# A change to a kernel

A Trainium2 kernel in raw Bass. Each change is traced through the code before it is run; then its result is given, and at the end why.

## The inputs

From the reference program:

~~~python
D_MODEL = 1024
BATCH = 1
SEQ = 256
DEPTH = 1
N_HEADS = 8
HEAD_DIM = 64
ATTN_WIDTH = N_HEADS * HEAD_DIM
ATTN_SCALE = HEAD_DIM ** -0.5
IDX_HEADS = 8
IDX_DIM = 64
IDX_SCALE = (IDX_HEADS ** -0.5) * (IDX_DIM ** -0.5)
TOPK_MAX = 256
Q_BLOCK = 128
CONV_CH = 512
CONV_WIDTH = 31
N_BRANCH = 2
N_BUCKETS = 32
MAX_DISTANCE = 128
N_EXPERTS = 32
TOP_K_EXPERTS = 4
D_EXPERT = 1024
SWIGLU_LIMIT = 7.0
SWIGLU_ALPHA = 1.702
PLE_DIM = 256
LN_EPS = 1e-5
DEEPNORM_ALPHA = (2 * DEPTH) ** 0.25
DEEPNORM_BETA = (8 * DEPTH) ** -0.25
IN_SPLITS = [ATTN_WIDTH, ATTN_WIDTH, ATTN_WIDTH, IDX_HEADS * IDX_DIM, IDX_DIM, IDX_HEADS,
             2 * CONV_CH, D_MODEL, D_MODEL]
IN_COLS = sum(IN_SPLITS)
kernel_name = "hybrid_dsa_conformer_moe_block"
_drawn_inputs = setup_inputs
def setup_inputs(seed: int = 0) -> dict:
    key = jax.random.key(seed)
    ks = jax.random.split(key, 26)
    f32 = jnp.float32
    def nrm(k, shape, fan_in, scale=1.0):
        return jax.random.normal(k, shape, f32) * (scale * fan_in ** -0.5)
    def small(k, shape, s=0.02):
        return jax.random.normal(k, shape, f32) * s
    L = DEPTH
    return {
        "x": jax.random.normal(ks[0], (BATCH, SEQ, D_MODEL), f32),
        "p": jax.random.normal(ks[1], (DEPTH, BATCH, SEQ, PLE_DIM), f32),
        "w_in": nrm(ks[2], (L, D_MODEL, IN_COLS), D_MODEL),
        "b_in": small(ks[3], (L, IN_COLS)),
        "w_o_attn": nrm(ks[4], (L, ATTN_WIDTH, D_MODEL), ATTN_WIDTH),
        "w_dw": nrm(ks[5], (L, CONV_WIDTH, CONV_CH), CONV_WIDTH),
        "b_dw": small(ks[6], (L, CONV_CH)),
        "conv_ln_g": 1.0 + small(ks[7], (L, CONV_CH)),
        "conv_ln_b": small(ks[8], (L, CONV_CH)),
        "w_o_conv": nrm(ks[9], (L, CONV_CH, D_MODEL), CONV_CH),
        "w_out": nrm(ks[10], (L, D_MODEL, D_MODEL), D_MODEL, DEEPNORM_BETA),
        "ln1_g": 1.0 + small(ks[11], (L, D_MODEL)),
        "ln1_b": small(ks[12], (L, D_MODEL)),
        "w_router": nrm(ks[13], (L, D_MODEL, N_EXPERTS), D_MODEL),
        "b_router": small(ks[14], (L, N_EXPERTS), 0.01),
        "w_gate_up": nrm(ks[15], (L, N_EXPERTS, D_MODEL, 2 * D_EXPERT), D_MODEL),
        "b_gate_up": small(ks[16], (L, N_EXPERTS, 2 * D_EXPERT)),
        "w_down": nrm(ks[17], (L, N_EXPERTS, D_EXPERT, D_MODEL), D_EXPERT, DEEPNORM_BETA),
        "b_down": small(ks[18], (L, N_EXPERTS, D_MODEL)),
        "w_ple_gate": nrm(ks[19], (L, D_MODEL, D_MODEL), D_MODEL),
        "w_ple_proj": nrm(ks[20], (L, PLE_DIM, D_MODEL), PLE_DIM, DEEPNORM_BETA),
        "ln2_g": 1.0 + small(ks[21], (L, D_MODEL)),
        "ln2_b": small(ks[22], (L, D_MODEL)),
        "rel_bias": small(ks[23], (N_BUCKETS, N_HEADS), 0.5),
    }
def setup_inputs(seed=0):
    import zlib
    import numpy as np
    out = dict(_drawn_inputs(seed))
    spreads = {}
    factors = {'b_dw': 3.281,
     'conv_ln_g': 4.217,
     'conv_ln_b': 4.547,
     'b_router': 3.382,
     'b_gate_up': 8.0,
     'b_down': 6.627,
     'ln2_g': 2.748,
     'ln2_b': 2.828}
    for name, (base, spread) in spreads.items():
        noise = np.random.default_rng([zlib.crc32(name.encode()), seed]).standard_normal(out[name].shape)
        drawn = base * np.exp(spread * noise) if base else spread * noise
        out[name] = __import__('jax').numpy.asarray(drawn.astype(out[name].dtype))
    for name, factor in factors.items():
        out[name] = (out[name] * factor).astype(out[name].dtype)
    return out
~~~

## The kernel

This version passes the check below. Parts that the changes do not touch are left out, as marked.

~~~python
import concourse.bass as bass
from concourse import mybir
from contextlib import ExitStack
import math
import numpy as np
D, S, P = 1024, 256, 128
NT = S // P
KD = D // P
H, HD = 8, 64
TOPK = min(256, S // 4)
IDX_SCALE = (8 ** -0.5) * (64 ** -0.5)
CW, CC = 31, 512
# ... lines 13 to 15 left out
NE, TOPE = 32, 4
# ... lines 17 to 21 left out
ALPHA = 2 ** 0.25
# ... lines 23 to 35 left out
PAIR = 2 * SLOT
FRONT = ([("in", QI0, 256), ("in", QI0 + 256, 256), ("in", KI0, 72)]
# ... lines 38 to 44 left out
CPE = 6
# ... lines 46 to 57 left out
    def up(self, k=1):
        self.n += k
        return self.n
def program(nc, x, xT, pT, w_in, bT, bki, b_in, w_oa, w_oc, w_out, dwT, convT, ln1T, ln1g, ln1b, w_r, b_r,
# ... lines 62 to 65 left out
    with ctx:
# ... lines 67 to 71 left out
        bank = [ctx.enter_context(nc.psum_tensor(f"bank{i}", [P, 512], F32)) for i in range(8)]
        def view(at, n):
            return arena[:, at:at + n]
        x1 = view(0, 2048).rearrange("p (t d) -> p t d", t=NT)
        x_sb = x1
        SC = 2048
        U = CW - 1 + S
        u_sb = view(SC, 4 * U).rearrange("p (a t) -> p a t", a=4)
        ch_pair = view(SC, 512).rearrange("p (a t) -> p a t", a=2)
        ch_sum = view(SC + 512, 256)
        score = view(SC + 1144, 384)
        rest = view(SC + 1528, 384)
        amask = view(SC + 1912, 384)
        relu = view(SC + 2296, 768).rearrange("p (b s) -> p b s", b=2)
        pT_h = view(SC + 2296, 768).rearrange("p (b s) -> p b s", b=2)
        std = view(SC + 1144, 256)
        warm = view(SC + 3072, 256)
        res = x_sb
        resT = view(SC, 2048).rearrange("p (k t) -> p k t", k=KD)
        lng1, lnb1 = view(SC + 2048, 1024), view(SC + 3072, 1024)
        XT = view(SC, 1024).rearrange("p (k q c) -> p k q c", k=KD, q=2)
        ysb = view(SC + 1024, 512)
        h_gate, h_up, sg = (view(SC + 2048 + 512 * j, 512) for j in range(3))
        G2 = view(SC + 3584, 512).rearrange("p (q t) -> p q t", q=2)
        gt, up, act = h_gate, h_up, h_gate
        h_gate_b, h_up_b = view(SC + 1536, 512), ysb
# ... lines 98 to 101 left out
        wpp = view(SC + 4096, 2048).rearrange("p (k d) -> p k d", k=2)
        pge = view(SC + 2048, 2048).rearrange("p (t d) -> p t d", t=NT)
# ... lines 104 to 130 left out
        ident, upper, ones = view(o, P), view(o + 2 * P, P), view(o + 3 * P, P)
# ... lines 132 to 144 left out
        mv = view(o + 353, 4).rearrange("p (t h) -> p t h", t=NT)
# ... lines 146 to 149 left out
        NEP = NE + 2
        mask = view(o + 392, NT * NEP).rearrange("p (t e) -> p t e", t=NT)
        gate = view(o + 460, NT * NEP).rearrange("p (t e) -> p t e", t=NT)
        slot1 = view(o + 528, NT * NEP).rearrange("p (t e) -> p t e", t=NT)
        rl = view(o + 596, NT * NE).rearrange("p (t e) -> p t e", t=NT)
        br = view(o + 660, NE)
        bgu = view(o + 692, NE * 16).rearrange("p (e f) -> p e f", e=NE)
        selg = view(o + 1204, 512).rearrange("p (q t h c) -> p q t h c", q=2, t=NT, h=2)
        need = view(o + 1716, 1)[0:MORE, :]
        pass_c = view(o + 1717, 2)[0:MORE, :]
        above, expert_no = pass_c[:, 0:1], pass_c[:, 1:2]
# ... lines 161 to 166 stand in the diff
        sel = sb("sel", [P, 4 * CAP])[:, :].rearrange("p (t q c) -> p t q c", t=NT, q=2)
        ln1_col = sb("ln1_col", [P, 2 * KD])
        route_sum = sb("route_sum", [P, 2 * NE])
        route_bias = view(EX + 20224, KD * NE).rearrange("p (k e) -> p k e", k=KD)
        picked = sb("picked", [P, NT, NE])
        more = sb("more", [1, LIST + 1], I32)
        wide = sb("wide", [1, NE], I32)
        total = [[bank[2 * t + n] for n in range(2)] for t in range(NT)]
        gate_sum, up_sum, gate_turned, up_turned = bank[4], bank[5], bank[6], bank[7]
        e_in = [sem(f"expert_slot{i}_in") for i in range(ES)]
        more_out = sem("more_out")
# ... lines 178 to 201 left out
        ple_in, pple_done, pple_out = sem("ple_in"), sem("pple_done"), sem("pple_out")
# ... lines 203 to 229 left out
        d_done = sem("d_done")
        rows_out = sem("rows_out")
        slot_moved = sem("slot_moved")
        comb_done = sem("comb_done")
        h_ready = sem("h_ready")
        hT_done, hT_out, pg_done, pge_ready = sem("hT_done"), sem("hT_out"), sem("pg_done"), sem("pge_ready")
        var2, std2, t_chain, out_ready, out_done = (
            sem("var2"), sem("std2"), sem("t_chain"), sem("out_ready"), sem("out_done"))
# ... lines 238 to 246 left out
        def front_used(i):
            what, c0, n = FRONT[i]
            if c0 == KI0:
                return wi_done, 1
            if c0 in (V0, V0 + 256) and what == "in":
                return v_done, 2 + 2 * (c0 > V0)
            if what == "in":
                return tile_done, 2 * sum(w == "in" and b != KI0 and not V0 <= b < QI0 for w, b, _ in FRONT[:i + 1])
            if what == "out":
                return mix_done, 2 + c0 // 256
# ... lines 257 to 259 left out
        NG = NE * CPE + 1
        NMP = NG + 2
# ... lines 262 to 276 left out
        def slot_of(n, size=PAIR):
            return view(RING + PAIR * (((NF - NS + 1) // 2 % (NS // 2) + slot_no[n]) % ES), size)
# ... lines 279 to 286 left out
        def load_pair(sp, n, e, c, piece=None):
            if n == LAST:
                to = slot_of(n).rearrange("p (r d) -> p r d", r=2)
# ... lines 290 to 294 left out
            if n == NG - 1:
                for half, done in enumerate((e_in[slot_no[n]], last_down_in)):
                    at = slice(half * SLOT, (half + 1) * SLOT)
                    sp.dma_start(slot_of(n)[:, at], pair_source(e, c)[:, at]).then_inc(done, 16)
                return
            if piece is not None:
                size = PAIR // PIECES[n]
                at = slice(piece * size, (piece + 1) * size)
                sp.dma_start(slot_of(n)[:, at], pair_source(e, c)[:, at]).then_inc(e_in[slot_no[n]], 16)
                return
            if n in JOINED:
                sp.dma_start(slot_of(n, 2 * PAIR), rows_of_two(e, c)).then_inc(e_in[slot_no[n]], 16)
                return
            sp.dma_start(slot_of(n), pair_source(e, c)).then_inc(e_in[slot_no[n]], 16)
        def pair_read(n):
            e, c = divmod(n - (1 if n > PP else 0), CPE)
            if c == 3:
                return gu_done, 2 * e + 2
            if c == CPE - 1:
                return d_done, 3 * e + 2
            return chunk_used, e * (CPE - 2) + (c + 1 if c < 4 else c)
        lng2, lnb2 = slot_of(NG - 2)[:, 0:D], slot_of(NG - 2)[:, D:2 * D]
        pple = slot_of(PP)[:, 0:2 * D].rearrange("p (t d) -> p t d", t=NT)
        h_sb = slot_of(NG - 1)[:, 0:2 * D].rearrange("p (t d) -> p t d", t=NT)
        hT = slot_of(NG - 1)[:, 2 * D:4 * D].rearrange("p (k t) -> p k t", k=KD)
        def by_rows(a, r):
# ... lines 321 to 336 stand in the diff
                    mm = pe.matmul(bank[b + k // 4][:, (k % 4) * P:(k % 4 + 1) * P], x1[:, t, k * P:(k + 1) * P],
                                   sel[:, t, :, :], start=(t == 0), stop=(t == NT - 1))
                if k % 4 == 3:
                    mm.then_inc(gath_done, 1)
        def first_gather(pe, t, ks):
            for k in ks:
                if t == 1 and k % 4 == 0:
                    pe.wait_ge(x1_ready, 3 + k // 4)
                mm = pe.matmul(bank[2 - 2 * t + k // 4][:, (k % 4) * P:(k % 4 + 1) * P], x1[:, t, k * P:(k + 1) * P],
                               sel[:, t, :, :], start=True, stop=True)
                if k % 4 == 3:
                    mm.then_inc((gath_first, gath_done)[t], 1)
        def turn_gates(pe, of, to=up_turned):
            for t in range(NT):
                mm = pe.transpose(to[:, t * P:(t + 1) * P], of[:, t].rearrange("p h c -> p (h c)"), ident)
            return mm
        def product(pe, to, rows, w, first, last):
            for half in range(2):
                mm = pe.matmul(to[half * CAP:(half + 1) * CAP, :], rows, w[:, half * 512:(half + 1) * 512],
                               start=first, stop=last)
            return mm
        def turn(pe, rows, to):
            for j in range(4):
                mm = pe.transpose(to[:, j * P:(j + 1) * P], rows[:, j * P:(j + 1) * P], ident)
# ... lines 361 to 364 left out
        def combine(pe, q, first=False, last=False, done=None, rows=ysb, ts=range(NT)):
            for t in ts:
                for n in range(2):
                    a = n * CAP
                    mm = pe.matmul(total[t][n][:, :], G2[a:a + CAP, q, t * P:(t + 1) * P], rows[a:a + CAP, :],
# ... lines 370 to 378 left out
        def swiglu(v, e, b, of_gate, of_up, gt, up, to, two, n=None):
# ... lines 380 to 388 left out
            for j in range(2):
                at = slice(256 * j, 256 * j + 256)
# ... lines 391 to 409 left out
        def sigmoid(a, e, b, two):
            r = e * 2 + b
            a.wait_ge(sig_in, r + 1)
            a.activation(sg, h_gate_b if b else gt, ACT.Sigmoid, scale=SW_ALPHA).then_inc(sig_out, 1 if two else 2)
# ... lines 414 to 446 left out
        def xt_out(a, n, b0=4):
            for b in range(2):
                a.wait_ge(gath_done, (n - 1) * 2 + (b + 1))
                a.activation(XT[:, 4 * b:4 * b + 4, :, :], bank[b0 + b][:, :].rearrange("p (k q c) -> p k q c", k=4, q=2),
                             ACT.Identity).then_inc(xt_half if b == 0 else xt_ready, 1)
# ... lines 452 to 455 left out
        with nc.Block() as block:
            @block.sync
            def _(sp):
                what, c0, n = FRONT[0]
                for quarter in range(4):
                    sp.dma_start(w_view(0)[:, 2 * quarter:2 * quarter + 2, :],
                                 src[what][2 * quarter * P:(2 * quarter + 2) * P, c0:c0 + n].rearrange("(k p) c -> p k c", p=P)
# ... lines 463 to 468 left out
                for i, (what, c0, n) in enumerate(FRONT):
# ... lines 470 to 476 left out
                    sp.dma_start(w_view(i), src[what][:, c0:c0 + n].rearrange("(k p) c -> p k c", p=P)
# ... lines 478 to 495 left out
                for n in range(2):
                    sp.dma_start(ysb[n * CAP:n * CAP + NE, :], b_dn[:, n * 512:(n + 1) * 512]).then_inc(bias_rows, 16)
                pieces = Tally()
                for n in range(ES, NG):
# ... lines 500 to 512 left out
                for m in range(2):
                    n = NG + m
                    sp.wait_ge(*pair_read(last_in[n]))
                    sp.dma_start(slot_of(n), w_pg[m * 512:(m + 1) * 512, :].rearrange("(p r) d -> p (r d)", r=4)
                                 ).then_inc(e_in[slot_no[n]], 16)
                sp.wait_ge(*pair_read(NG - 2))
# ... lines 519 to 522 left out
                with sp.If(n_more > 0):
                    with sp.Fori(0, n_more) as r:
                        e = sp.value_load(more[0:1, bass.ds(r, 1)], min_val=0, max_val=NE - 1)
                        sp.wait_ge(d_done, r * 3 + (3 * NE - 1))
                        for c in range(CPE):
                            load_pair(sp, NMP + c, e, c)
                for n in range(2 * NT):
                    t, at = n // 2, slice((n % 2) * 512, (n % 2 + 1) * 512)
                    sp.wait_ge(out_ready, n + 1)
                    sp.dma_start(out[t * P:(t + 1) * P, at], pge[:, t, at]).then_inc(out_done, 16)
                sp.wait_ge(out_done, 16 * 2 * NT)
            @block.gpsimd
            def _(g):
                n = Tally()
                g.memset(ident, 0.0).then_inc(pool_chain, 1)
# ... lines 538 to 549 left out
                g.affine_select(out=ident, in_=ident, compare_op=ALU.not_equal, fill=1.0, base=0,
# ... lines 551 to 570 left out
                g.memset(ysb, 0.0).then_inc(zeroed, 1)
            @block.tensor
            def _(pe):
# ... lines 574 to 612 left out
                for t in range(NT):
                    mm = pe.transpose(bank[7][:, t * 8:t * 8 + 8], wiT_at(t)[64:72, :], ident[64:72, 64:72])
# ... lines 615 to 663 left out
                def turn_probs(h):
                    if h >= 2:
                        pe.wait_ge(pt_out, h - 1)
                    for j, at in enumerate((0, P, 2 * P)):
                        mm = pe.transpose(bank[4 + h % 2][:, j * P:(j + 1) * P], logit[:, h, at:at + P], ident)
                    mm.then_inc(pt_done, 1)
                def times_values(g):
                    pe.wait_ge(pt_out, g + 2)
                    for lo, t, first, last in ((0, 0, True, True), (P, 0, True, False), (S, 1, False, True)):
                        for h in (g, g + 1):
                            a, to = (h % 2) * 64, slice(min(lo, P), min(lo, P) + P)
# ... lines 675 to 712 left out
                def mix(t, j, ks=range(KD)):
                    for k in ks:
# ... lines 715 to 722 left out
                def turn_res(t, j):
# ... lines 724 to 726 left out
                    for k in range(2):
                        mm = pe.transpose(turn_bank(t, j)[:, k * P:(k + 1) * P],
                                          res[:, t, (2 * j + k) * P:(2 * j + k + 1) * P], ident)
                    mm.then_inc(rt_done, 1)
                def route(t, ks):
                    for k in ks:
# ... lines 733 to 754 left out
                def keep_clock(n):
                    for _ in range(n):
                        pe.matmul(bank[0][:, 0:S], ident, lnb1[:, 0:S], start=True, stop=True)
# ... lines 758 to 781 left out
                for _ in range(1):
                    pe.matmul(bank[7][:, 0:S], ident, lnb1[:, 0:S], start=True, stop=True)
# ... lines 784 to 795 left out
                def pair(n):
                    i, count = arrival[n]
                    pe.wait_ge(e_in[i], count)
                    return slot_of(n)
                def use_gate_up(e, q, weights, wait_xt=False, ends=False):
                    def part(k, g, w):
                        return product(pe, (gate_sum, up_sum)[g], XT[:, k, q, :], w[:, g * 1024:(g + 1) * 1024],
                                       k == 0, k == KD - 1)
                    for k in range(KD - 2):
# ... lines 805 to 813 left out
                        at = slice(k % 2 * SLOT, (k % 2 + 1) * SLOT)
                        mm = part(k, 0, w[:, at])
                        if wait_xt and k < 2:
                            mm.then_inc(piece_used, 1)
                        mm = part(k, 1, w[:, at])
# ... lines 819 to 827 left out
                    for g in range(2):
                        if g and ends:
                            pe.wait_ge(last_up_in[0], 16)
                        part(KD - 2, g, w[:, 0:SLOT])
# ... lines 832 to 834 left out
                        part(KD - 1, g, w[:, SLOT:PAIR]).then_inc(gu_done, 1)
                def turn_sums(e, j):
                    rows, to = ((h_gate, gate_turned), (h_up, up_turned))[j]
# ... lines 838 to 842 left out
                    elif e:
                        pe.wait_ge(rows_out, 2 * e)
# ... lines 845 to 847 left out
                def first_round(e, q, weights, ks):
                    for k in ks:
# ... lines 850 to 852 left out
                        for g, to in enumerate((gate_sum, up_sum)):
                            product(pe, to, XT[:, k, q, :], w[:, g * 1024:(g + 1) * 1024], k == 0, False)
                def use_gate_up_twice(e, q, weights, ahead):
                    for k in range(KD):
# ... lines 857 to 862 left out
                        for g, to in enumerate((gate_turned, up_turned)):
# ... lines 864 to 866 left out
                        if k >= ahead:
                            for g, to in enumerate((gate_sum, up_sum)):
# ... lines 869 to 875 left out
                def use_down(e, weights, begins=False, ends=False):
                    pe.wait_ge(sig_in, e * 2 + 2)
                    for i in range(2):
                        w = weights(4 + i)
                        for r in range(4):
# ... lines 881 to 884 left out
                            mm = product(pe, gate_turned, down_rows(act, i, r), w[:, r * 1024:(r + 1) * 1024],
# ... lines 886 to 890 left out
                    mm.then_inc(d_done, 3)
                def use_down_twice(e, weights):
# ... lines 893 to 895 left out
                    for i in range(2):
# ... lines 897 to 899 left out
                        first, second = (act, up_sum), (act_b, gate_turned)
                        for a, to in ((first, second), (second, first))[i]:
                            if i == 0 and to is gate_turned:
                                pe.wait_ge(t_read, 2 * e + 2)
                                pe.wait_ge(act_ready, 4 * e + 4)
                            for r in range(4):
                                mm = product(pe, to, down_rows(a, i, r), w[:, r * 1024:(r + 1) * 1024],
                                             (i, r) == (0, 0), (i, r) == (1, 3))
                                if e == 0 and r == 1 and to is (gate_turned, up_sum)[i]:
                                    mm.then_inc(piece_used, 1)
                            if i == 1:
                                mm.then_inc(d_done, 1)
                        if i == 0:
                            mm.then_inc(chunk_used, 1)
                def rows_of(e, q, last=False, done=None):
                    pe.wait_ge(rows_out, e * 2 + 2)
# ... lines 916 to 925 left out
                def turn_bias(to):
                    pe.wait_ge(bias_gates, 1)
                    for t in range(NT):
                        mm = pe.transpose(to[:, t * P:(t + 1) * P], gate_rows[:, t, :], ident)
                    mm.then_inc(bias_turned, 1)
                def embed(e):
# ... lines 932 to 934 left out
                    for j, to in enumerate((gate_sum, up_sum)):
# ... lines 936 to 941 left out
                def embedded(e):
                    if e > PP_E and e % 2 == 1:
                        pe.wait_ge(pple_out, 2 * ((e - PP_E) // 2 + 1))
                def one_round(e):
                    q = e % 2
                    weights = lambda c: pair(load_no(e, c))
# ... lines 948 to 956 left out
                    else:
                        pe.wait_ge(rows_out, 2 * e)
# ... lines 959 to 971 left out
                def two_rounds(e):
                    q = e % 2
                    weights = lambda c: pair(load_no(e, c))
# ... lines 975 to 980 left out
                    if e == 0:
# ... lines 982 to 984 left out
                        turn_bias(gate_turned)
                        pe.wait_ge(xt_ready, 1)
                    first_round(e, q, weights, range(2))
                    if e:
                        pe.wait_ge(rows_out, 2 * e)
# ... lines 990 to 992 left out
                    for k in range(KD):
                        for t in range(NT):
                            mm = pe.matmul(gate_turned[:, k * CAP:(k + 1) * CAP], x1[:, t, k * P:(k + 1) * P],
# ... lines 996 to 1002 left out
                    for j, (rows, to) in enumerate(((h_gate, gate_sum), (h_up, up_sum))):
# ... lines 1004 to 1006 left out
                    for j, (rows, to) in enumerate(((h_gate_b, gate_turned), (h_up_b, up_turned))):
# ... lines 1008 to 1011 left out
                    for t in range(NT):
                        mm = pe.transpose(gate_sum[:, t * P:(t + 1) * P],
                                          selg[:, q, t].rearrange("p h c -> p (h c)"), ident)
# ... lines 1015 to 1019 left out
                    pe.wait_ge(rows_out, 2 * e + 1)
                    pe.wait_ge(h_out, 6 * e + 6)
                    combine(pe, 1 - q, rows=rows_b).then_inc(d_done, 1)
                    if q == 0:
                        turn_gates(pe, selg[:, 1]).then_inc(sgt_done, 1)
                    pe.wait_ge(rows_out, 2 * e + 2)
                    if e in (PP_E, PP_E + 2):
                        embed(e)
                for e in range(NE):
                    if e % 2 == 0:
                        if e:
                            pe.wait_ge(xt_ready, e // 2 + 1)
                            pe.wait_ge(selg_ready, e // 2 + 1)
                    pe.br_ne(flag, 0, f"pe_two_rounds{e}", f"pe_one_round{e}")
                    nc.switch_bb(f"pe_one_round{e}", parent=top)
                    one_round(e)
                    pe.br(f"pe_rounds_done{e}")
                    nc.switch_bb(f"pe_rounds_done{e}", parent=top)
                pe.br_ne(flag, 0, "pe_more", "pe_no_more")
                nc.switch_bb("pe_no_more", parent=top)
# ... lines 1040 to 1062 stand in the diff
                    two_rounds(e)
                    pe.br(f"pe_rounds_done{e}")
                nc.switch_bb("pe_more", parent=top)
                n_more = pe.value_load(more[0:1, LIST:LIST + 1], min_val=0, max_val=LIST)
                rows_of(NE - 1, 1)
                with pe.Fori(0, n_more) as r:
                    e = r + NE
                    def weights(c):
                        n = NMP + c
                        i, count = arrival[n]
                        pe.wait_ge(e_in[i], r * 16 + count)
                        return slot_of(n)
# ... lines 1075 to 1080 left out
                    for j, (rows, to) in enumerate(((h_gate, gate_turned), (h_up, up_turned))):
# ... lines 1082 to 1087 left out
                for t in range(NT):
                    for n in range(2):
                        pe.matmul(total[t][n][:, :], ident, gate[:, 0, NE:NE + 1].to_broadcast([P, 512]),
                                  start=False, stop=True).then_inc(comb_done, 1)
# ... lines 1092 to 1094 left out
            def _(a):
# ... lines 1096 to 1119 left out
                for j in range(2):
                    evac(qiT[:, j, TOPK:S], ACT.Identity, bT_sb[:, j:j + 1], lo=TOPK)
# ... lines 1122 to 1125 left out
                a.activation(tab_sb, bank[7][:, 0:S + P], ACT.Identity).then_inc(tab_ready, 1)
# ... lines 1127 to 1129 left out
                for j in range(2, 4):
                    evac(qiT[:, j, TOPK:S], ACT.Identity, bT_sb[:, j:j + 1], lo=TOPK)
                a.wait_ge(wi_done, 1)
                for t in range(NT):
                    a.activation(wiT_at(t)[64:72, :], bank[6][64:72, t * P:(t + 1) * P], ACT.Identity).then_inc(wiT_out, 1)
                for half in range(2):
                    a.activation(kiT[half * 64:half * 64 + 64, :], bank[6][0:64, 0:S], ACT.Identity,
                                 bias=bki_sb[half * 64:half * 64 + 64, :]).then_inc(ki_out, 1)
                a.wait_ge(bq_ready, 1)
                for j in range(2):
                    evac(qT[:, j, :], ACT.Identity, bq[:, j:j + 1], 0.125)
# ... lines 1141 to 1150 left out
                for j in range(2, 4):
                    evac(qT[:, j, :], ACT.Identity, bq[:, j:j + 1], 0.125)
                for j in range(4):
                    evac(kT[:, j, :], ACT.Identity, bT_sb[:, 8 + j:9 + j])
                def conv_pair(c):
                    for j in range(2):
                        evac(cy[:, 2 * c + j, :], ACT.Identity, bT_sb[:, 12 + 2 * c + j:13 + 2 * c + j])
                    for j in range(2):
                        evac(cg[:, 2 * c + j, :], ACT.Sigmoid, bT_sb[:, 16 + 2 * c + j:17 + 2 * c + j])
                conv_pair(0)
                a.wait_ge(max_ready, 2)
                for h in range(H):
                    for t, (lo, n) in enumerate(((0, P), (P, S))):
# ... lines 1164 to 1166 left out
                for j in range(8):
                    evac(sga[:, j, :], ACT.Sigmoid, bT_sb[:, 20 + j:21 + j])
                for g in range(0, H, 2):
                    for h in (g, g + 1):
# ... lines 1171 to 1173 left out
                        a.activation(pT_h[:, h % 2, :], bank[4 + h % 2][:, 0:3 * P], ACT.Identity).then_inc(pt_out, 1)
                    for j in (g, g + 1):
                        evac(sgc[:, j, :], ACT.Sigmoid, bT_sb[:, 28 + j:29 + j])
                    a.wait_ge(pv_done, g + 2)
                    a.activation(attnT[:, g // 2, :], bank[6][:, 0:S], ACT.Identity).then_inc(attn_out, 1)
# ... lines 1179 to 1181 left out
                a.activation(cg, cy, ACT.Sigmoid).then_inc(csig_ready, 1)
# ... lines 1183 to 1185 left out
                def root(t):
                    a.wait_ge(var1, t + 1)
                    a.activation(rstd[:, t:t + 1], mv[:, t, 1:2], ACT.Sqrt, bias=epsc).then_inc(std1, 1)
                def turned(t, j):
                    a.wait_ge(rt_done, 4 * t + j + 1)
                    a.activation(resT[:, 2 * j:2 * j + 2, t * P:(t + 1) * P],
                                 turn_bank(t, j)[:, 0:2 * P].rearrange("p (k t) -> p k t", k=2), ACT.Identity
                                 ).then_inc(rt_out, 1)
                root(0)
                for t in range(NT):
                    for j in range(4):
                        turned(t, j)
# ... lines 1198 to 1200 left out
                for b in range(2):
                    a.wait_ge(gath_first, b + 1)
                    a.activation(XT[:, 4 * b:4 * b + 4, :, :],
                                 bank[2 + b][:, :].rearrange("p (k q c) -> p k q c", k=4, q=2), ACT.Identity
                                 ).then_inc(xt_first, 1)
                a.activation(ssum[:, 0, 0:1], epsc, ACT.Sigmoid)
                top = nc.cur_bb
                flag = a.alloc_register("act_two_rounds")
                def gates_out(e, q, of):
                    a.wait_ge(sgt_done, e + 1)
                    a.activation(G2[:, q, :], of[:, 0:S], ACT.Identity).then_inc(g2_out, 1)
                def sums_out(e):
                    for j, (rows, of) in enumerate(((h_gate, gate_sum), (h_up, up_sum))):
                        a.wait_ge(gu_done, e * 2 + (1 + j))
                        a.activation(rows.rearrange("p (r m) -> p r m", r=4), in_rows(of[:, :], 4), ACT.Identity).then_inc(h_out, 2 + 2 * j)
                def rows_from(of, to):
                    a.activation(ysb, of[:, :], ACT.Identity).then_inc(rows_out, to)
# ... lines 1218 to 1220 left out
                def bias_out(of):
                    a.wait_ge(bias_turned, 1)
                    a.activation(G2[:, 1, :], of[:, 0:S], ACT.Identity).then_inc(bias_ready, 1)
                def embedded(e):
                    if e in (PP_E, PP_E + 2):
                        t = (e - PP_E) // 2
                        for j, of in enumerate((gate_sum, up_sum)):
                            a.wait_ge(pple_done, 2 * t + j + 1)
                            a.activation(pple[:, t, j * 512:(j + 1) * 512], of[:, :], ACT.Identity).then_inc(pple_out, 1)
                def one_round(e):
                    if e % 2 == 0:
                        gates_out(e, 0, up_turned)
                    if e == 0:
                        bias_out(up_turned)
                    sums_out(e)
                    read_flag(a, flag, e + 1)
                    sigmoid(a, e, 0, False)
                    if e % 2 == 0:
                        gates_out(e + 1, 1, up_sum)
# ... lines 1240 to 1246 stand in the diff
                        gates_out(e, 0, up_turned)
                    if e == 0:
                        bias_out(gate_turned)
                    a.wait_ge(t_done, 7 * e + 1)
                    a.activation(XT_b, gate_turned[:, :].rearrange("p (k c) -> p k c", k=KD), ACT.Identity
                                 ).then_inc(h_out, 1)
                    for j, (rows, of) in enumerate(((h_gate, gate_sum), (h_up, up_sum))):
                        a.wait_ge(gu_done, 2 * e + 1 + j)
                        a.activation(rows.rearrange("p (r m) -> p r m", r=4), in_rows(of[:, :], 4), ACT.Identity).then_inc(h_out, 1)
                    read_flag(a, flag, e + 1)
                    a.activation(h_gate_b.rearrange("p (r m) -> p r m", r=4), in_rows(gate_turned[:, :], 4), ACT.Identity).then_inc(h_out, 1)
                    sigmoid(a, e, 0, True)
                    a.wait_ge(t_done, 7 * e + 4)
                    a.activation(h_up_b.rearrange("p (r m) -> p r m", r=4), in_rows(up_turned[:, :], 4), ACT.Identity).then_inc(h_out, 1)
                    a.wait_ge(t_done, 7 * e + 7)
                    a.activation(G2[:, 1 - q, :], gate_sum[:, 0:S], ACT.Identity).then_inc(h_out, 1)
                    next_gathered(e)
                    sigmoid(a, e, 1, True)
                    a.wait_ge(d_done, 3 * e + 1)
                    a.activation(rows_b, gate_turned[:, :], ACT.Identity).then_inc(rows_out, 1)
                    a.wait_ge(d_done, 3 * e + 2)
                    rows_from(up_sum, 1)
# ... lines 1269 to 1280 left out
                with a.Fori(0, n_more) as r:
# ... lines 1282 to 1284 left out
                    sums_out(e)
                    sigmoid(a, e, 0, False)
                    a.wait_ge(d_done, e * 3 + 3)
                    rows_from(gate_turned, 2)
                a.br("act_last")
                nc.switch_bb("act_experts", parent=top)
                for e in range(NE):
                    a.br_ne(flag, 0, f"act_two_rounds{e}", f"act_one_round{e}")
                    nc.switch_bb(f"act_one_round{e}", parent=top)
                    one_round(e)
                    a.br(f"act_rounds_done{e}")
# ... lines 1296 to 1309 stand in the diff
            def _(v):
                c = Tally()
                nc.vector.memset(warm, 0.0).then_inc(warm_ready, 1)
                nc.vector.memset(qiT[:, :, 0:TOPK], 0.0).then_inc(no_index, 1)
                nc.vector.memset(amask[0:TOPK, 0:P], 0.0).then_inc(no_index, 1)
                v.wait_ge(relb_in, 32)
                nc.vector.tensor_copy(relb_copies.rearrange("b (c h) -> b c h", h=H),
                                      relb_sb[:, :].unsqueeze(1).to_broadcast([NB, NC, H])).then_inc(relb_copied, 1)
                v.wait_ge(small_in, 16 * 4)
                nc.vector.tensor_scalar(bq, bT_sb[:, 4:8], 0.125, None, ALU.mult).then_inc(bq_ready, 1)
                v.wait_ge(wi_done, 2)
# ... lines 1321 to 1325 left out
                for h in range(H):
                    v.wait_ge(relu_out, h + 1)
                    for t, (lo, n) in enumerate(((0, P), (P, S))):
# ... lines 1329 to 1338 left out
                for r in range(TOPK // 8):
                    for t, (lo, n) in enumerate(((0, P), (P, S))):
# ... lines 1341 to 1378 left out
                for t, (lo, n) in enumerate(((0, P), (P, S))):
# ... lines 1380 to 1383 left out
                for half in range(2):
                    at = slice(2 * half, 2 * half + 2)
                    v.wait_ge(tile_out, 16 + 4 * half)
                    nc.vector.tensor_tensor(u_sb[:, at, CW - 1:U], cy[:, at, :], cg[:, at, :], ALU.mult).then_inc(v_chain, 1)
                    v.wait_ge(v_chain, c.up())
                    for a in (2 * half, 2 * half + 1):
# ... lines 1390 to 1393 left out
                    with v.Fori(0, (CW - 1) // TAPS) as i:
                        for k in range(TAPS):
                            j = i * TAPS + (k + 1)
                            for a in (2 * half, 2 * half + 1):
# ... lines 1398 to 1402 left out
                    if half == 0:
# ... lines 1404 to 1406 left out
                        for t, (lo, n) in enumerate(((0, P), (P, S))):
# ... lines 1408 to 1457 left out
                def residual(t, j):
                    at = slice(j * 256, (j + 1) * 256)
                    v.wait_ge(mix_done, 1 if t == 0 else 2 + j)
                    nc.vector.scalar_tensor_tensor(res[:, t, at], x_sb[:, t, at], ALPHA, mix_bank(t, j),
                                                   ALU.mult, ALU.add).then_inc(res_ready, 1)
                    v.wait_ge(res_ready, 4 * t + j + 1)
                    nc.vector.bn_stats(stats4[:, t, j, :], res[:, t, at]).then_inc(v_chain, 1)
                    c.up()
                def moments(t):
                    v.wait_ge(v_chain, c.n)
                    nc.vector.bn_aggr(mv[:, t, :], stats4[:, t, :, :]).then_inc(var1, 1)
                    v.wait_ge(var1, t + 1)
                    v.wait_ge(ln_in, 32)
                def scale(t, j):
                    at = slice(j * 512, (j + 1) * 512)
                    v.wait_ge(rt_done, 4 * t + 2 * j + 2)
                    nc.vector.scalar_tensor_tensor(x1[:, t, at], res[:, t, at], mv[:, t, 0:1], lng1[:, at],
# ... lines 1475 to 1480 left out
                def shift(t, j):
                    at = slice(j * 512, (j + 1) * 512)
                    v.wait_ge(v_chain, c.n)
                    nc.vector.scalar_tensor_tensor(x1[:, t, at], x1[:, t, at], rstd[:, t:t + 1], lnb1[:, at],
                                                   ALU.mult, ALU.add).then_inc(x1_ready, 1)
                def pick(t):
                    v.wait_ge(rl_done, t + 1)
                    nc.vector.scalar_tensor_tensor(rl[:, t, :], route_sum[:, 0:NE], mv[:, t, 0:1], bank[t][:, 0:NE],
# ... lines 1489 to 1571 left out
                flag = v.alloc_register("dve_two_rounds")
                def next_pair(e, turned, n):
                    if e % 2 == 1 and e < NE - 1:
                        v.wait_ge(turned, n)
                        select(v, e + 1, e // 2 + 2)
                def list_out():
                    v.wait_ge(list_done, 1)
                    nc.vector.tensor_copy(more[:, :], bank[6][0:1, 3 * NE:3 * NE + LIST + 1]).then_inc(more_out, 1)
                def one_round(e):
                    next_pair(e, sgt_done, e + 1)
                    if e == 0:
# ... lines 1583 to 1588 stand in the diff
                    select_second(v, e, e % 2)
                    read_flag(v, flag, e + 1)
                    swiglu(v, e, 0, gate_sum, up_sum, gt, up, act, True)
                    next_pair(e, t_done, 7 * e + 7)
                    swiglu(v, e, 1, gate_turned, up_turned, h_gate_b, h_up_b, act_b, True)
                v.wait_ge(wide_ready, 1)
                read_flag(v, flag, 0)
                v.br("dve_experts")
                for e in range(NE):
                    nc.switch_bb(f"dve_two_rounds{e}", parent=top)
                    two_rounds(e)
# ... lines 1600 to 1602 left out
                with v.Fori(0, n_more) as r:
# ... lines 1604 to 1607 left out
                                            None, ALU.subtract).then_inc(slot_moved, 1)
                    v.wait_ge(slot_moved, r + 1)
                    select(v, e, r + (NE // 2 + 1))
                    swiglu(v, e, 0, gate_turned, up_turned, gt, up, act, False, r + NE)
                v.br("dve_last")
                nc.switch_bb("dve_experts", parent=top)
                for e in range(NE):
                    v.br_ne(flag, 0, f"dve_two_rounds{e}", f"dve_one_round{e}")
                    nc.switch_bb(f"dve_one_round{e}", parent=top)
                    one_round(e)
                    v.br(f"dve_rounds_done{e}")
# ... lines 1619 to 1649 stand in the diff
                        at = slice(j * 512, (j + 1) * 512)
                        nc.vector.scalar_tensor_tensor(pge[:, t, at], pge[:, t, at], mv[:, t, 0:1], lng2[:, at],
                                                       ALU.subtract, ALU.mult).then_inc(t_chain, 1)
                        if j == 0:
                            v.wait_ge(std2, t + 1)
                            nc.vector.reciprocal(rstd[:, t:t + 1], rstd[:, t:t + 1]).then_inc(t_chain, 1)
                            c.up()
                        v.wait_ge(t_chain, c.up())
                        nc.vector.scalar_tensor_tensor(pge[:, t, at], pge[:, t, at], rstd[:, t:t + 1], lnb2[:, at],
                                                       ALU.mult, ALU.add).then_inc(out_ready, 1)
_INS = ["x", "xT", "pT", "w_in", "bT", "bki", "b_in", "w_oa", "w_oc", "w_out", "dwT", "convT", "ln1T", "ln1g", "ln1b", "w_r",
        "b_r", "w_gu", "bguT", "w_dn", "b_dn", "w_pg", "w_pp", "ln2g", "ln2b", "relb", "onehot", "passes"]
def kernel(x, p, w_in, b_in, w_o_attn, w_dw, b_dw, conv_ln_g, conv_ln_b, w_o_conv, w_out, ln1_g, ln1_b,
# ... lines 1663 to 1669 left out
    def by_rows(a):
        a = _np.asarray(a)
        return a.reshape(a.shape[0], 2, P, 4).swapaxes(2, 3).reshape(a.shape)
# ... lines 1673 to 1676 left out
    placed = [b[c:c + n] for c, n in ((QI0, 512), (Q0, 512), (K0, 512), (CA0, 512), (CG0, 512), (GA0, D), (GC0, D))]
    given = {
        "x": by_rows(x[0]), "xT": _np.asarray(x[0]).T, "pT": _np.asarray(p[0, 0]).T, "w_in": w_in[0],
        "bT": _np.concatenate([rows(a) for a in placed], axis=1),
        "bki": _np.concatenate([b[KI0:WI0], b[KI0:WI0]])[:, None], "b_in": b,
        "w_oa": w_o_attn[0], "w_oc": w_o_conv[0], "w_out": by_rows(w_out[0]),
# ... lines 1683 to 1685 left out
        "ln1g": by_rows(ln1_g)[0], "ln1b": by_rows(ln1_b)[0], "w_r": turned_rows(w_router[0]), "b_r": b_router[0],
# ... lines 1687 to 1697 left out
    out = nc.dram_tensor("out_0", (S, D), _mybir.dt.float32, kind="ExternalOutput").ap()
# ... lines 1699 to 1701 left out
    return r.results[0]["out_0"].reshape(1, S, D)
~~~

## The check

Each version is built for the chip and then run in the instruction-level simulator with its race detector on. The run must end, and the outputs must be finite and agree with the reference within bounds. A version can fail by a data race, a semaphore race, a deadlock, NaN or inf, wrong values, a read of memory that it has not written, or a refusal by the build. The simulator fills memory that was never written with NaN and refuses most reads of bytes that still belong to an earlier tile.

## Change 1, to the kernel above

~~~diff
--- before.py
+++ after.py
@@ -161,6 +161,7 @@
         place = view(o + 1719, LIST)[0:MORE, :]
         iota_c = view(o + 1735, WIDE)
         stats4 = view(o + 1895, 48).rearrange("p (t a b) -> p t a b", t=NT, a=4)
+        stats2 = (stats4[:, 0], view(SC, 48).rearrange("p (a b) -> p a b", a=8))
         assert o + 1943 + 512 <= 31575 + NS * SLOT
         relb_sb = sb("relb_sb", [NB, H])
         wr_sb = sb("wr_sb", [P, KD, NE])
@@ -321,16 +322,19 @@
             return a.rearrange("p (r m) -> p m r", r=r)
         def in_rows(a, r):
             return a.rearrange("p (m r) -> p r m", r=r)
-        def pg_view(k, j):
-            return slot_of(NG + k // 4)[:, (k % 4) * D + j * 256:(k % 4) * D + (j + 1) * 256]
+        H_PARTS = ((0, 0, 2), (0, 2, 2), (0, 4, 4), (1, 0, 4), (1, 4, 4))
+        PG_PARTS = (((0, 256), (256, 256), (512, 256), (768, 256)),
+                    ((0, 256), (256, 256), (512, 256), (768, 128), (896, 128)))
+        def pg_view(k):
+            return slot_of(NG + k // 4)[:, (k % 4) * D:(k % 4 + 1) * D]
         def mix_bank(t, j):
             if t == 0:
                 return bank[4 + j // 2][:, (j % 2) * 256:(j % 2) * 256 + 256]
             return bank[(6, 7, 2, 3)[j]][:, 0:256]
         def turn_bank(t, j):
             return bank[((0, 1, 4, 5), (4, 5, 4, 5))[t][j]]
-        def gate_bank(t, j):
-            return bank[4 * t + j][:, 0:256]
+        def gate_bank(t, part):
+            return bank[(4 * t + part, 3)[part == 4]]
         def gather(pe, b=4, ks=range(KD)):
             for k in ks:
                 for t in range(NT):
@@ -1040,23 +1044,40 @@
                 rows_of(NE - 1, 1, True, comb_done)
                 pe.br("pe_last")
                 nc.switch_bb("pe_last", parent=top)
-                for t in range(NT):
-                    for n in range(2):
-                        pe.wait_ge(h_ready, 2 * t + n + 1)
-                        for k in range(4 * n, 4 * n + 4):
-                            mm = pe.transpose(bank[4 + 2 * t + n][:, (k % 4) * P:(k % 4 + 1) * P],
-                                              h_sb[:, t, k * P:(k + 1) * P], ident)
-                        mm.then_inc(hT_done, 1)
-                for t in range(NT):
-                    pe.wait_ge(hT_out, 2 * t + 2)
-                    for j, ks in ((0, range(4)), (1, range(4)), (0, range(4, KD)), (1, range(4, KD)), (2, range(KD)), (3, range(KD))):
-                        for k in ks:
-                            if t == 0 and j == 0 and k % 4 == 0:
-                                pair(NG + k // 4)
-                            mm = pe.matmul(gate_bank(t, j), hT[:, k, t * P:(t + 1) * P], pg_view(k, j),
-                                           start=(k == 0), stop=(k == KD - 1))
-                        if k == KD - 1:
-                            mm.then_inc(pg_done, 1)
+                def turn_h(i):
+                    t, k0, n = H_PARTS[i]
+                    pe.wait_ge(h_ready, i + 1)
+                    for k in range(k0, k0 + n):
+                        mm = pe.transpose(bank[4 + 2 * t + k // 4][:, (k % 4) * P:(k % 4 + 1) * P],
+                                          h_sb[:, t, k * P:(k + 1) * P], ident)
+                    mm.then_inc(hT_done, 1)
+                def ple_gate(t, part, ks, turned):
+                    c0, n = PG_PARTS[t][part]
+                    pe.wait_ge(hT_out, turned)
+                    for k in ks:
+                        mm = pe.matmul(gate_bank(t, part)[:, 0:n], hT[:, k, t * P:(t + 1) * P],
+                                       pg_view(k)[:, c0:c0 + n], start=(k == 0), stop=(k == KD - 1))
+                    if k == KD - 1:
+                        mm.then_inc(pg_done, 1)
+                turn_h(0)
+                turn_h(1)
+                pair(NG)
+                ple_gate(0, 0, range(2), 1)
+                turn_h(2)
+                ple_gate(0, 1, range(2), 1)
+                ple_gate(0, 0, range(2, 4), 2)
+                ple_gate(0, 1, range(2, 4), 2)
+                turn_h(3)
+                pair(NG + 1)
+                ple_gate(0, 0, range(4, KD), 3)
+                ple_gate(0, 1, range(4, KD), 3)
+                turn_h(4)
+                ple_gate(0, 2, range(KD), 3)
+                ple_gate(0, 3, range(KD), 3)
+                for part in range(4):
+                    ple_gate(1, part, range(KD), 5)
+                pe.wait_ge(pge_ready, 4)
+                ple_gate(1, 4, range(KD), 5)
                 pe.br("pe_end")
                 for e in range(NE):
                     nc.switch_bb(f"pe_two_rounds{e}", parent=top)
@@ -1240,7 +1261,10 @@
                     next_gathered(e)
                     embedded(e)
                     a.wait_ge(d_done, 3 * e + 3)
-                    rows_from(gate_turned, 2)
+                    if e < NE - 1:
+                        rows_from(gate_turned, 2)
+                    else:
+                        a.activation(ysb[:, 0:256], gate_turned[:, 0:256], ACT.Identity).then_inc(rows_out, 1)
                 def two_rounds(e):
                     q = e % 2
                     if q == 0:
@@ -1296,14 +1320,15 @@
                     nc.switch_bb(f"act_rounds_done{e}", parent=top)
                 a.br_ne(flag, 0, "act_more", "act_last")
                 nc.switch_bb("act_last", parent=top)
-                for n in range(2 * NT):
-                    a.wait_ge(hT_done, n + 1)
-                    a.activation(hT[:, 4 * (n % 2):4 * (n % 2) + 4, (n // 2) * P:(n // 2 + 1) * P],
-                                 bank[4 + n][:, :].rearrange("p (k t) -> p k t", k=4), ACT.Identity).then_inc(hT_out, 1)
+                for i, (t, k0, n) in enumerate(H_PARTS):
+                    a.wait_ge(hT_done, i + 1)
+                    a.activation(hT[:, k0:k0 + n, t * P:(t + 1) * P],
+                                 bank[4 + 2 * t + k0 // 4][:, k0 % 4 * P:(k0 % 4 + n) * P].rearrange("p (k t) -> p k t", k=n),
+                                 ACT.Identity).then_inc(hT_out, 1)
                 for t in range(NT):
-                    for j in range(4):
-                        a.wait_ge(pg_done, 4 * t + j + 1)
-                        a.activation(pge[:, t, j * 256:(j + 1) * 256], gate_bank(t, j), ACT.Sigmoid).then_inc(pge_ready, 1)
+                    for part, (c0, n) in enumerate(PG_PARTS[t]):
+                        a.wait_ge(pg_done, 4 * t + part + 1)
+                        a.activation(pge[:, t, c0:c0 + n], gate_bank(t, part)[:, 0:n], ACT.Sigmoid).then_inc(pge_ready, 1)
                     a.wait_ge(var2, t + 1)
                     a.activation(rstd[:, t:t + 1], mv[:, t, 1:2], ACT.Sqrt, bias=epsc).then_inc(std2, 1)
             @block.vector
@@ -1583,6 +1608,9 @@
                         list_out()
                     read_flag(v, flag, e + 1)
                     swiglu(v, e, 0, gate_turned, up_turned, gt, up, act, False)
+                    if e == NE - 1:
+                        v.wait_ge(d_done, 3 * e + 3)
+                        nc.vector.tensor_copy(ysb[:, 256:512], gate_turned[:, 256:512]).then_inc(rows_out, 1)
                 def two_rounds(e):
                     if e == 0:
                         list_out()
@@ -1619,31 +1647,35 @@
                     nc.switch_bb(f"dve_rounds_done{e}", parent=top)
                 v.br_ne(flag, 0, "dve_more", "dve_last")
                 nc.switch_bb("dve_last", parent=top)
-                for n in range(2 * NT):
-                    t, at = n // 2, slice((n % 2) * 512, (n % 2 + 1) * 512)
-                    v.wait_ge(comb_done, n + 1)
-                    nc.vector.scalar_tensor_tensor(h_sb[:, t, at].rearrange("p (r m) -> p r m", r=4),
-                                                   x1[:, t, at].rearrange("p (r m) -> p r m", r=4), ALPHA,
-                                                   in_rows(total[t][n % 2][:, :], 4),
+                for t, k0, n in H_PARTS:
+                    half, r0 = k0 // 4, k0 % 4
+                    at = slice(k0 * P, (k0 + n) * P)
+                    v.wait_ge(comb_done, 2 * t + half + 1)
+                    nc.vector.scalar_tensor_tensor(h_sb[:, t, at].rearrange("p (r m) -> p r m", r=n),
+                                                   x1[:, t, at].rearrange("p (r m) -> p r m", r=n), ALPHA,
+                                                   in_rows(total[t][half][:, :], 4)[:, r0:r0 + n, :],
                                                    ALU.mult, ALU.add).then_inc(h_ready, 1)
                 c = Tally()
                 for t in range(NT):
-                    for j in range(4):
-                        at = slice(j * 256, (j + 1) * 256)
-                        v.wait_ge(pge_ready, 4 * t + j + 1)
-                        v.wait_ge(pple_out, 2 * t + j // 2 + 1)
+                    for part, (c0, n) in enumerate(PG_PARTS[t]):
+                        at = slice(c0, c0 + n)
+                        half, m0 = c0 // 512, c0 % 512 // 4
+                        v.wait_ge(pge_ready, 4 * t + part + 1)
+                        v.wait_ge(pple_out, 2 * t + half + 1)
                         nc.vector.tensor_tensor(pge[:, t, at], pge[:, t, at], pple[:, t, at], ALU.mult).then_inc(t_chain, 1)
                         v.wait_ge(t_chain, c.up())
-                        v.wait_ge(h_ready, 2 * t + j // 2 + 1)
+                        v.wait_ge(h_ready, len(H_PARTS))
                         nc.vector.tensor_tensor(pge[:, t, at].rearrange("p (m r) -> p m r", r=4),
                                                 pge[:, t, at].rearrange("p (m r) -> p m r", r=4),
-                                                by_rows(h_sb[:, t, j // 2 * 512:(j // 2 + 1) * 512], 4)[:, j % 2 * 64:(j % 2 + 1) * 64, :],
+                                                by_rows(h_sb[:, t, half * 512:(half + 1) * 512], 4)[:, m0:m0 + n // 4, :],
                                                 ALU.add).then_inc(t_chain, 1)
                         v.wait_ge(t_chain, c.up())
-                        nc.vector.bn_stats(stats4[:, t, j, :], pge[:, t, at]).then_inc(t_chain, 1)
-                        c.up()
+                        wide_part = 256 >> t
+                        for at in range(c0, c0 + n, wide_part):
+                            nc.vector.bn_stats(stats2[t][:, at // wide_part, :], pge[:, t, at:at + wide_part]).then_inc(t_chain, 1)
+                            c.up()
                     v.wait_ge(t_chain, c.n)
-                    nc.vector.bn_aggr(mv[:, t, :], stats4[:, t, :, :]).then_inc(var2, 1)
+                    nc.vector.bn_aggr(mv[:, t, :], stats2[t][:, :, :]).then_inc(var2, 1)
                     v.wait_ge(var2, t + 1)
                     v.wait_ge(ln_in, 64)
                     for j in range(2):
~~~

### Trace

1. The hunks, in order.
- `stats2`: tile 0 keeps `stats4[:, 0]`; tile 1 gets `view(SC, 48)` as [8, 6], bytes shared with `XT`, `resT`, `u_sb`.
- `H_PARTS` (5 parts), `PG_PARTS` (4 and 5 parts), `pg_view(k)` a full row, `gate_bank` with part 4 in `bank[3]`.
- PE tail: `turn_h` and `ple_gate` interleaved; banks 0 to 7; `h_ready`, `hT_done`, `hT_out`, `pg_done`, new wait `pge_ready >= 4`.
- ACT `one_round`: for e = 31 only `ysb[:, 0:256]` is copied from `gate_turned`, `rows_out` +1.
- ACT tail: `hT` copied in 5 parts, `pge` in 4 + 5 parts.
- DVE `one_round`: for e = 31, waits `d_done >= 96`, copies `gate_turned[:, 256:512]` to `ysb`, `rows_out` +1.
- DVE tail: `h_sb` in 5 parts, `pge` parts, `bn_stats` into `stats2`.

2. The split copy at e = 31. `gate_turned` is `bank[6]`, one [128, 512] fp32 bank. `use_down` ends with `mm.then_inc(d_done, 3)`, so at e = 31 `d_done` goes from 93 to 96.
- ACT: `a.wait_ge(d_done, 3 * e + 3)`, then reads `gate_turned[:, 0:256]` on all 128 partitions.
- DVE: `v.wait_ge(d_done, 3 * e + 3)`, then reads `gate_turned[:, 256:512]` on all 128 partitions.
- Does anything order the two reads? Both are released by the same increment. DVE waits on nothing that the ACT copy raises, and ACT waits on nothing that the DVE copy raises; `rows_out` is waited on by PE alone in the printed lines.
- The Trainium skill, "PSUM — Partial Sum Buffer", states that two engines on one bank and quadrant at once raise a collision error, a ScalarE read against a VectorE read included, and also when the columns are disjoint.
- Before the change `rows_from(gate_turned, 2)` read the whole bank from ACT alone. The change creates an unordered ACT read and DVE read of bank 6, in every quadrant.

3. Is that path taken? Expert 31 runs `one_round` when its flag is 0. `product` writes `to[half * CAP:(half + 1) * CAP, :]` for two halves of a 128-partition bank, which points to CAP = 64; its definition is left out. The mean load is 256 × 4 / 32 = 32 tokens per expert. The router bias has spread 0.01 × 3.382, about 0.034, small beside logits of spread near 1. A load above 64 is improbable, so expert 31 should run one round. The lines that set the flag are left out.

4. `rows_out` at e = 31. It stands at 62 before, and each copy adds 1. `rows_of` waits `rows_out >= e * 2 + 2` = 64, which needs both increments. Value 63 is waited on only in `two_rounds` (`2 * e + 1`), a branch where these copies do not run. The two writes to `ysb` are disjoint. The last reader of `ysb` is the PE combine for expert 30, the same hazard that the old copy had behind `d_done`; its place in PE `one_round` is left out. In the `act_more` loop `rows_from(gate_turned, 2)` continues from 64. The counts agree.

5. DVE `h_sb` parts. (0,0,2): `comb_done >= 1`, columns 0:256, rows 0:2 of bank 0. (0,2,2): `>= 1`, columns 256:512, rows 2:4. (0,4,4): `>= 2`, bank 1. (1,0,4): `>= 3`, bank 2. (1,4,4): `>= 4`, bank 3. Each row is 128 wide, so shapes [P, n, 128] match, and `h_ready` ends at 5.

6. PE writes over `total`. Is a bank of `total` overwritten while DVE still reads it?
- `ple_gate(0, 0, range(2), 1)` writes bank 0 after `turn_h(1)` waited `h_ready >= 2`: both DVE reads of bank 0 are complete.
- `ple_gate(0, 1, range(2), 1)` writes bank 1 after `turn_h(2)` waited `h_ready >= 3`.
- Parts 2 and 3 write banks 2 and 3 after `turn_h(4)` waited `h_ready >= 5`.
Each group has its own bank, with `start` at k = 0, so no group clears another's bits.

7. PE transposes against ACT reads. `turn_h(0)` writes bank 4 columns 0:256 and raises `hT_done` to 1. ACT then reads `bank[4][:, 0:256]`. `turn_h(1)` writes bank 4 columns 256:512 after `pe.wait_ge(h_ready, 2)` only. Is that write ordered after the ACT read? `hT_out >= 1` is first waited on in `ple_gate(0, 0, range(2), 1)`, which comes after `turn_h(1)`. ACT part 0 waits only `hT_done >= 1`. A PE write and an ACT read of bank 4, same quadrants, disjoint columns, have no order between them. In the old code each ACT copy waited for all four transposes of its bank. By the rule in step 2 this is a second bank conflict, and the `pe_last` block runs whatever the flags are. Parts 2, 3 and 4 fill banks 5, 6 and 7 whole and signal after the fourth transpose, which leaves those clean.

8. `hT_out` waits. k 0:2 needs 1, k 2:4 needs 2, k 4:8 needs 3; tile 1 needs 5. All are as written. `hT_out >= 5` also ends the ACT reads of banks 4 to 7 before tile 1's gates write them. `pair(NG)` precedes k = 0 and `pair(NG + 1)` precedes k = 4. Part 4 reuses bank 3 behind `pe.wait_ge(pge_ready, 4)`, raised by the ACT read of tile 0 part 3. `pg_done` rises in part order 1 to 9, matching `4 * t + part + 1`. No cycle arises: `pge_ready` 4 depends on `pg_done` 4 alone.

9. DVE gate parts. For tile 1 part 3: c0 = 768, half 1, m0 = 64, 32 groups; part 4: c0 = 896, m0 = 96, 32 groups, ending at 128. `wide_part` is 256 for tile 0 (indices 0 to 3) and 128 for tile 1 (0,1 / 2,3 / 4,5 / 6 / 7). All eight entries are written before `bn_aggr`, behind `v.wait_ge(t_chain, c.n)`, and chunks within a tile are equal in size. `at` is reassigned at the start of each part and in the final loop. `stats2[1]` lies over `XT`, whose PE readers precede the combine that raises `comb_done`; DVE has waited for 4. `pge` starts at `SC + 2048`, clear of it.

10. Weighing. Values, counts and progress hold in steps 4 to 6, 8 and 9. Two PSUM bank conflicts remain. Met first is the ACT and DVE pair of reads of bank 6 at expert 31, released together by `d_done` 96, provided the flag is 0. The PE write against the ACT read of bank 4 follows in the tail and is unordered on every path. The race detector should report a bank conflict; a pass needs a detector that tracks addresses only.

Verdict before the run: it fails with a data race (chance of passing: 6 in 100).

### Result

The version failed with a data race.

~~~text
PsumBankConflict: PSUM bank conflict (core 0): Activation READ(bank6) and the earlier DVE READ(bank6) both use PSUM bank 6, partitions 0-31, and nothing orders them: the earlier instruction is DVE instruction #717 and engine Activation is only synchronized with DVE instructions through #716.
Prior Instruction I-15496 : DVE TensorCopy wait:S[d_done]>=96 out=[dt.float32@arena_set+3328:[[56151, 128], [1, 256]]] in=[dt.float32@bank6_set+256:[[512, 128], [1, 256]]]  update:S[rows_out]++1
Current Instruction I-11703 : ACT Activation wait:S[d_done]>=96 out=[dt.float32@arena_set+3072:[[56151, 128], [1, 256]]] in=[dt.float32@bank6_set:[[512, 128], [1, 256]], 0, 1, 0] func=ActivationFunctionType.Identity  update:S[rows_out]++1
~~~

## Trying a fix

Step 2 found it: DVE #717 and the ACT copy read bank6 in partitions 0-31, both released by `d_done>=96`. Splitting by partition halves separates the quadrants and keeps both engines. Step 7's conflict needs a cure too: another bank for `H_PARTS` part 1.

~~~diff
--- before.py
+++ after.py
@@ -324,4 +324,5 @@
             return a.rearrange("p (m r) -> p r m", r=r)
         H_PARTS = ((0, 0, 2), (0, 2, 2), (0, 4, 4), (1, 0, 4), (1, 4, 4))
+        H_BANKS = (4, 7, 5, 6, 7)
         PG_PARTS = (((0, 256), (256, 256), (512, 256), (768, 256)),
                     ((0, 256), (256, 256), (512, 256), (768, 128), (896, 128)))
@@ -1049,5 +1050,5 @@
                     pe.wait_ge(h_ready, i + 1)
                     for k in range(k0, k0 + n):
-                        mm = pe.transpose(bank[4 + 2 * t + k // 4][:, (k % 4) * P:(k % 4 + 1) * P],
+                        mm = pe.transpose(bank[H_BANKS[i]][:, (k % 4) * P:(k % 4 + 1) * P],
                                           h_sb[:, t, k * P:(k + 1) * P], ident)
                     mm.then_inc(hT_done, 1)
@@ -1265,5 +1266,5 @@
                         rows_from(gate_turned, 2)
                     else:
-                        a.activation(ysb[:, 0:256], gate_turned[:, 0:256], ACT.Identity).then_inc(rows_out, 1)
+                        a.activation(ysb[0:P // 2, :], gate_turned[0:P // 2, :], ACT.Identity).then_inc(rows_out, 1)
                 def two_rounds(e):
                     q = e % 2
@@ -1324,5 +1325,5 @@
                     a.wait_ge(hT_done, i + 1)
                     a.activation(hT[:, k0:k0 + n, t * P:(t + 1) * P],
-                                 bank[4 + 2 * t + k0 // 4][:, k0 % 4 * P:(k0 % 4 + n) * P].rearrange("p (k t) -> p k t", k=n),
+                                 bank[H_BANKS[i]][:, k0 % 4 * P:(k0 % 4 + n) * P].rearrange("p (k t) -> p k t", k=n),
                                  ACT.Identity).then_inc(hT_out, 1)
                 for t in range(NT):
@@ -1611,5 +1612,5 @@
                     if e == NE - 1:
                         v.wait_ge(d_done, 3 * e + 3)
-                        nc.vector.tensor_copy(ysb[:, 256:512], gate_turned[:, 256:512]).then_inc(rows_out, 1)
+                        nc.vector.tensor_copy(ysb[P // 2:P, :], gate_turned[P // 2:P, :]).then_inc(rows_out, 1)
                 def two_rounds(e):
                     if e == 0:
~~~

ACT now reads bank 6 in partitions 0-63, DVE in 64-127, so no quadrant is shared; `rows_out` still ends at 64. Part 1 of `H_PARTS` goes to bank 7, and PE waits for `hT_out >= 2` before `turn_h(4)` writes that bank again. The risks are an earlier reader of bank 7 in left-out lines, and a detector that compares whole banks. The second looks small, since the message names partitions 0-31. Chance of passing: 86 in 100.

The patched version passed the check.

The run confirms that ACT and DVE may read bank 6 together in separate quadrants, and that bank 7 was free for part 1; the patched version was not run on a chip. The patch cures the fault and keeps both engines on the copy, with no wait added. It gives up the column split: each engine now covers 512 columns on 64 partitions, not 256 on 128. The split by partitions and the move of part 1 to bank 7 were not tested apart.

## Why change 1 failed

The rule is the one that step 2 takes from the Trainium skill, "PSUM — Partial Sum Buffer": two engines may not use one bank and quadrant at once, even read against read on disjoint columns. Before the change, ACT alone evacuated the bank at expert 31. On a chip, overlapping reads end with status 1004 and mostly wrong data, by the same page. The rule also covers the PE write against the ACT read of bank 4 in step 7, which was not reported; before the change, each ACT copy followed all four transposes of its bank.

The trace in hindsight. Step 2 decided it, with the right pair of reads. One statement in step 8 is false: "`pge_ready` 4 depends on `pg_done` 4 alone". ACT first waits on `hT_done` 1 to 5 and `pg_done` 1 to 3; all are raised before `pe.wait_ge(pge_ready, 4)`, so the finding of no cycle stands. Step 3 inferred CAP = 64 and a zero flag, because the lines that set them are left out; the message shows that expert 31 ran one round. Step 4 left the last reader of `ysb` to unprinted lines. The result settles the doubt in step 10: the detector tracks banks, not only addresses, and the pass of the patched version shows that it tells quadrants apart. The bank 4 conflict of step 7 holds in the code, but the first run stopped earlier, and the patched version removed it before any run could report it.

To carry over. When a change lets two engines use one PSUM bank, check that a semaphore orders the two accesses or that they lie in different quadrants, or move one of them to another bank; disjoint columns and read-only access give no protection.
